# A change to a kernel

A Trainium2 kernel in raw Bass. Each change is traced through the code before it is run; then its result is given, and at the end why.

## The inputs

From the reference program:

~~~python
D_MODEL = 1024
BATCH = 1
SEQ = 256
DEPTH = 2
N_EVEN = (DEPTH + 1) // 2
N_ODD = DEPTH // 2
N_Q_HEADS = 8
N_KV_HEADS = 2
HEAD_DIM = 64
Q_GROUP = N_Q_HEADS // N_KV_HEADS
WINDOW = 128
ATTN_BLOCK = 128
ALIBI_MAX = 8.0
CONV_WIDTH_B = D_MODEL // 2
CONV_GROUPS_B = 8
CONV_K_B = 3
Q_DIM = N_Q_HEADS * HEAD_DIM
KV_DIM = N_KV_HEADS * HEAD_DIM
EVEN_IN = Q_DIM + 2 * KV_DIM + 3 * CONV_WIDTH_B
EVEN_MIX = Q_DIM + CONV_WIDTH_B
EVEN_SPLITS = (Q_DIM, Q_DIM + KV_DIM, Q_DIM + 2 * KV_DIM, Q_DIM + 2 * KV_DIM + CONV_WIDTH_B, Q_DIM + 2 * KV_DIM + 2 * CONV_WIDTH_B)
LRU_WIDTH = D_MODEL
LRU_HEADS = 8
LRU_HEAD_DIM = LRU_WIDTH // LRU_HEADS
CONV_K_C = 4
LRU_C = 8.0
D_FF = (D_MODEL * 7) // 2
N_EXPERTS = 8
TOP_K = 2
MOE_BLOCK = 128
NORM_EPS = 1e-6
NEG_INF = -1e30
ROPE_THETA = 10000.0
Q_BLOCK = 128
BIG = 1e9
NSA_HEADS = 8
NSA_KV_GROUPS = 2
NSA_HEADS_PER_GROUP = NSA_HEADS // NSA_KV_GROUPS
CMP_BLOCK = 32
CMP_STRIDE = 16
CMP_HIDDEN = 256
SLC_BLOCK = 64
SLC_TOPK = 16
def setup_inputs(seed=0):
    out = dict(first_inputs(seed))
    for name, value in second_inputs(seed + 1).items():
        if name != "x":
            out[name + "_2"] = value
    return out
def setup_inputs(seed=0):
    import zlib
    import numpy as np
    out = dict(_drawn_inputs(seed))
    spreads = {}
    factors = {'hy_q_gain': 6.118,
     'hy_k_gain': 2.854,
     'rg_gate_a_b': 50.456,
     'rg_gate_x_b': 28.748,
     'cmp_pos_k_2': 32.298,
     'cmp_pos_v_2': 3.238,
     'diff_lk1_2': 5.555,
     'diff_lk2_2': 8.0,
     'sgu_norm_2': 7.964,
     'b_merge_2': 8.0,
     'hy_sinks': 8.0,
     'diff_subln_2': 2.954}
    for name, (base, spread) in spreads.items():
        noise = np.random.default_rng([zlib.crc32(name.encode()), seed]).standard_normal(out[name].shape)
        drawn = base * np.exp(spread * noise) if base else spread * noise
        out[name] = __import__('jax').numpy.asarray(drawn.astype(out[name].dtype))
    for name, factor in factors.items():
        out[name] = (out[name] * factor).astype(out[name].dtype)
    return out
~~~

## The kernel

This version passes the check below. Parts that the changes do not touch are left out, as marked.

~~~python
import math
from contextlib import ExitStack
import concourse.bass as bass
import numpy as np
from concourse import mybir
SEQ, D, KT = 256, 1024, 8
F_DENSE, F_SECOND, F_EXPERT, EXPERTS = 3584, 2816, 3584, 8
COLS = [("norm", 64), ("qk_gain", 2), ("hy_conv", 12), ("rg_conv", 32), ("rg_cb", 8), ("rg_ab", 8),
        ("rg_xb", 8), ("rg_lam", 8), ("router", 64), ("pos_kv", 64), ("cmp_w2", 512), ("b_merge", 48),
        ("sgu_b", 8), ("subln", 2)]
CONSTS = [("ident", 128), ("triu", 128), ("iota", 128), ("block", 8), ("cmp01", 32), ("cmpadd", 32),
          ("freq", 32)]
# ... lines 13 to 27 left out
    at, out = 0, {}
# ... lines 29 to 32 left out
class Signals:
# ... lines 34 to 40 left out
    def mark(self, name, *key, by=1):
        group = SEMAPHORE.get(name, name)
        n = self.count[group] = self.count.get(group, 0) + by
        if key:
            assert self.walked or (name, key) not in self.value, (name, key)
            self.value[name, key] = (name, n)
        return self.sem(name), by
    def also(self, name, key, other):
        self.value[name, key] = (other, self.count[SEMAPHORE.get(other, other)])
    def at(self, name, *key):
        if not self.walked and (name, key) not in self.value:
            return self.sem(name), 1
        other, n = self.value[name, key]
        return self.sem(other), n
    def now(self, name):
        return self.sem(name), self.count.get(SEMAPHORE.get(name, name), 0)
class Walk:
    def then_inc(self, sem, by):
        return self
# ... lines 60 to 63 left out
    def wait_ge(self, sem, value):
        if self.passed.get(sem.num, 0) < value:
            self.passed[sem.num] = value
            if self.real is not None:
                self.real.wait_ge(sem, value)
# ... lines 69 to 72 left out
    def activation(self, *a, **k):
        return self.real.activation(*a, **k) if self.real else WALK
# ... lines 75 to 78 left out
    def tensor_tensor(self, *a):
        return self.real.tensor_tensor(*a) if self.real else WALK
    def tensor_scalar(self, *a):
        return self.real.tensor_scalar(*a) if self.real else WALK
    def scalar_tensor_tensor(self, *a):
        return self.real.scalar_tensor_tensor(*a) if self.real else WALK
# ... lines 85 to 94 left out
    def dma_start(self, *a):
        return self.real.dma_start(*a) if self.real else WALK
class Unit:
# ... lines 98 to 106 left out
    def rows(self, h):
        J = self.shape[1]
        return slice(J * h // self.parts, J * (h + 1) // self.parts)
# ... lines 110 to 116 left out
def two_block_kernel(nc, A, out):
# ... lines 118 to 120 left out
    MUL, ADD, SUB, MAX, MIN, EQ = ALU.mult, ALU.add, ALU.subtract, ALU.max, ALU.min, ALU.is_equal
# ... lines 122 to 125 left out
    with ctx:
        sg = Signals(lambda name: ctx.enter_context(nc.semaphore(name)))
        mark, at, now, also = sg.mark, sg.at, sg.now, sg.also
        class Area:
            def __init__(self, at, tag):
                self.at, self.tag = at, tag
            def __call__(self, name, shape, dtype=F32):
# ... lines 133 to 135 left out
                t = nc.alloc_sbuf_tensor_at(f"{self.tag}_{name}", shape, dtype, offset=self.at)
# ... lines 137 to 144 left out
        x = low("x", [128, 2, D])
# ... lines 146 to 156 left out
        nv = low("nv", [128, 2, 4])
# ... lines 158 to 161 left out
        ARENA = low.at + 128
# ... lines 163 to 170 left out
        raw_at = [nc.alloc_sbuf_tensor_at(f"raw_{i}", [128, 2048], F32, offset=a)
                  for i, a in enumerate((ARENA + 24576, ARENA + 32768, LAST))]
# ... lines 173 to 204 left out
        def swiglu_units(tag, F, wg, wu, wd, first_down=None):
            chunks = cut(F)
            def down_units(f):
                f0, n = chunks[f]
                for i in range(n // 256):
                    add(f"{tag}.d{f}.{i}", rows_of(wd, f0 + 256 * i, f0 + 256 * i + 256, 0, D))
            for f, (f0, n) in enumerate(chunks):
                for kind, w in (("g", wg), ("u", wu)):
                    if n == 512:
                        pair(f"{tag}.{kind}{f}", w, f0, 512)
                    else:
                        add(f"{tag}.{kind}{f}.0", rows_of(w, 0, D, f0, f0 + 256))
# ... lines 217 to 224 left out
        add("hy.kv.0", rows_of(w, 0, D, 512, 768))
        for name, f0 in (("c", 1280), ("u", 1792), ("b", 768)):
            turned_pair(f"hy.{name}", w, f0)
        for i in (2, 3, 0, 1):
            add(f"hy.o.{i}", rows_of(A["hy_w_out"][0], 256 * i, 256 * i + 256, 0, D))
# ... lines 230 to 233 left out
        add("rg.y0.0", rows_of(w, 0, D, 0, 256))
        add("rg.g", A["rg_gates"].rearrange("h i j -> i h j"), False)
        add("rg.y0.1", rows_of(w, 0, D, 256, 512))
        turned_pair("rg.y1", w, 512)
        for i in range(4):
            add(f"rg.o.{i}", rows_of(A["rg_w_out"][0], 256 * i, 256 * i + 256, 0, D))
# ... lines 240 to 244 left out
        for l in range(2):
# ... lines 246 to 259 left out
            for i in range(4):
                add(f"s{l}.o.{i}", rows_of(A["w_out_2"][l], 256 * i, 256 * i + 256, 0, D))
# ... lines 262 to 279 left out
        def sync_weights(e, first, last):
            for u in units[first:last]:
                if u.before is None:
                    for s in u.slot.opened:
                        e.wait_ge(*at(*s))
                elif u.before.split:
                    e.wait_ge(*at("lo", u.before.name, u.before.parts - 1))
                else:
                    e.wait_ge(*at("used", u.before.name))
                e.dma_start(u.raw, u.src).then_inc(sg.sem(f"raw{u.slot.i}"), 16)
        def load(e, name, dst, src):
            e.dma_start(dst, src).then_inc(*mark(f"d_{name}", "in", by=16))
# ... lines 292 to 356 left out
        class Project:
            def __init__(self, key, names, i, n, *freed):
                self.key, self.tiles, self.i, self.n, self.freed = key, tiles(names), i, n, freed
            def go(self, e, tb, a=0, b=KT):
                for q in range(a, b):
                    if q == 0:
                        open_bank(e, 4 + tb, *[(*f, tb) for f in self.freed])
                    u, j = self.tiles[q]
                    s = slice(128 * tb, 128 * tb + 128)
                    e.wait_ge(*at("hTl", self.i, tb, q))
                    natural(e, [(AB[tb][:, 0:self.n], 0, self.n)], hTh[:, q, s], hTl[:, q, s], u, j, q == 0, q == 7,
                            tb == 1 and j == u.shape[1] - 1, (*self.key, tb) if q == 7 else None)
# ... lines 369 to 372 left out
            def go(self, e, f, a=0, b=None):
                y = f // 2
                two = len(self.units) == 2
                u = self.units[y if two else 0]
                o = AB[y][:, 256 * (f % 2):256 * (f % 2) + 256]
                end = f % 2 if two else f == 3
                for q in range(a, self.width if b is None else b):
                    if q == 0 and f % 2 == 0:
                        open_bank(e, 4 + y, *[(*g, y) for g in self.freed])
                    stop = q == self.width - 1
                    turned(e, o, self.hi[:, q, :], self.lo[:, q, :], u, q, 128 * (f % 2 if two else f), q == 0, stop,
                           stop and end, (*self.key, y) if stop and f % 2 else None)
# ... lines 385 to 413 left out
        def act_x(e, i, tb, n):
            e.wait_ge(*at("turned", "x", i, tb, n))
            for z in range(4):
                q = 4 * n + z
                t = e.activation(hTh[:, q, 128 * tb:128 * tb + 128], turns["x", i, tb, n][:, z * 128:z * 128 + 128],
                                 AF.Identity, scale=k("norm", 8 * i + q, 1))
            t.then_inc(*mark("hTh", i, tb, n))
        def act_sq(e, i, tb, n):
            e.wait_ge(*x_ready(i, tb, n))
            e.wait_ge(*now("sq"))
            e.activation(junk[:, :], x[:, tb, n * 512:n * 512 + 512], AF.Square,
                         accum_out=ss[:, tb, n:n + 1]).then_inc(*mark("sq", i, tb, n))
        def dve_x(e, i, tb, n):
            e.wait_ge(*at("hTh", i, tb, n))
            for z in range(4):
                q = 4 * n + z
                s = slice(128 * tb, 128 * tb + 128)
# ... lines 431 to 433 left out
        def dve_residual(e, i, tb, n):
            s = x[:, tb, n * 512:n * 512 + 512]
            e.wait_ge(*at("sum", "down", i, tb, n))
            e.tensor_tensor(s, s, ACC[2 * tb + n][:, :], ADD).then_inc(*mark("x", i, tb, n))
        def rsqrt(e, v, w, u, scalar):
            e.wait_ge(*now("step"))
            e.tensor_scalar(w.bitcast(I32), v.bitcast(I32), -0.5, float(0x5f3759df), MUL, ADD).then_inc(*mark("step"))
# ... lines 441 to 443 left out
                    e.scalar_tensor_tensor(u, w, v, w, MUL, MUL).then_inc(*mark("step"))
                else:
                    e.tensor_tensor(u, w, w, MUL).then_inc(*mark("step"))
                    e.wait_ge(*now("step"))
                    e.tensor_tensor(u, u, v, MUL).then_inc(*mark("step"))
                e.wait_ge(*now("step"))
                e.scalar_tensor_tensor(w, u, m, w, SUB, MUL).then_inc(*mark("step"))
            e.wait_ge(*now("step"))
        def r(i, tb, which=0):
            return rs[:, i % 2, tb, which:which + 1]
        def dve_root(e, i, tb):
            v, w, u = (nv[:, tb, y:y + 1] for y in range(3))
            for n in range(2):
                e.wait_ge(*at("sq", i, tb, n))
            e.scalar_tensor_tensor(v, ss[:, tb, 0:1], ss[:, tb, 1:2], num[:, 0:1], ADD, ADD).then_inc(*mark("step"))
            rsqrt(e, v, w, u, True)
        def dve_norm(e, i, tb):
            dve_root(e, i, tb)
            e.tensor_tensor(rs[:, i % 2, tb, :], num[:, 8:11], nv[:, tb, 1:2].to_broadcast([128, 3]),
                            MUL).then_inc(*mark("norm", i, tb))
        def act_boundary(e, i, d0, d1):
# ... lines 465 to 467 left out
            act_sq(e, i, 0, 0)
            act_sq(e, i, 0, 1)
            act_x(e, i, 1, 0)
            act_x(e, i, 1, 1)
            act_sq(e, i, 1, 0)
            act_sq(e, i, 1, 1)
            hi_after(e, d1)
        def dve_boundary(e, i, d0, d1):
            dve_residual(e, i, 0, 0)
            dve_residual(e, i, 0, 1)
            dve_x(e, i, 0, 0)
            dve_x(e, i, 0, 1)
            dve_residual(e, i, 1, 0)
            lo_after(e, d0, 0)
            dve_residual(e, i, 1, 1)
# ... lines 483 to 508 left out
        def act_keep(e, dst, key, i, tb, name, *nkey, which=0, func=AF.Identity, cols=slice(0, 512)):
            e.wait_ge(*at("sum", *key, tb))
            e.wait_ge(*at("norm", i, tb))
            e.activation(dst, AB[tb][:, cols], func, scale=r(i, tb, which)).then_inc(*mark(name, *nkey, tb))
        m = Area(ARENA, "hy")
# ... lines 514 to 532 left out
        on = m("on", [128, 2, 512])
# ... lines 534 to 590 left out
                    t = e.matmul(ACC[3][:, 64 * h:64 * h + 64], pT[z % 3][:, i * 128:i * 128 + 128],
                                 vn[:, s, h // 4, :], start=s == 0, stop=s == tb)
            t.then_inc(*mark("hy_av", z))
        def dve_hy_sink(e, tb):
            e.wait_ge(*at("hy_top", 5 if tb else 1))
            e.tensor_tensor(es[:, tb, :], nm[:, tb, :], nsink[:, :], SUB).then_inc(*mark("hy_sink", tb))
        def act_hy_sink(e, tb):
            e.wait_ge(*at("hy_sink", tb))
            e.activation(es[:, tb, :], es[:, tb, :], AF.Exp).then_inc(*mark("hy_es", tb))
        def dve_hy_o(e, tb):
            e.wait_ge(*at("hy_es", tb))
            e.tensor_tensor(den[:, tb, :], den[:, tb, :], es[:, tb, :], ADD).then_inc(*mark("step"))
            e.wait_ge(*now("step"))
            e.reciprocal(den[:, tb, :], den[:, tb, :]).then_inc(*mark("step"))
            e.wait_ge(*now("step"))
            e.wait_ge(*at("hy_av", 5 if tb else 1))
            e.tensor_tensor(by_head(on[:, tb, :]), by_head(ACC[3][:, :]),
                            den[:, tb, :].unsqueeze(2).to_broadcast([128, 8, 64]), MUL).then_inc(*mark("hy_o", tb))
        def pe_hy_oT(e, tb):
            e.wait_ge(*at("hy_o", tb))
            turn4(e, ("hy_o", tb), [on[:, tb, i * 128:i * 128 + 128] for i in range(4)], ("hy_mTl", "o", tb))
        def act_hy_oT(e, tb):
            e.wait_ge(*at("turned", "hy_o", tb))
            e.copy(mTh[:, 0:4, tb * 128:tb * 128 + 128], blocks4(turns["hy_o", tb][:, :])).then_inc(
                *mark("hy_mTh", "o", tb))
        def dve_hy_oT(e, tb):
            e.wait_ge(*at("hy_mTh", "o", tb))
            s = slice(tb * 128, tb * 128 + 128)
            e.tensor_tensor(mTl[:, 0:4, s], blocks4(turns["hy_o", tb][:, :]), mTh[:, 0:4, s].bitcast(F32),
                            SUB).then_inc(*mark("hy_mTl", "o", tb))
        def pe_idle(e, n):
            for _ in range(n):
                e.matmul(ACC[3][:, 0:128], ones[:, :], ones[:, :], start=True, stop=True)
        def pe_hy(e):
            e.wait_ge(*at("const", "all"))
            pe_idle(e, 8)
            e.wait_ge(*at("d_ident", "in"))
            pe_x(e, 0, 0, 0)
            pe_idle(e, 2)
# ... lines 630 to 639 stand in the diff
            pe_row(e, 0, 0)
            kv.go(e, 1)
            f = Features(("hy_c",), ["hy.c.0", "hy.c.1"], hTh, hTl, KT, ("hy_c",))
            f.go(e, 0)
            pe_row(e, 0, 1)
            f.go(e, 1)
            f.go(e, 2)
            for tb in range(2):
                e.wait_ge(*at("hy_qn", tb))
                turn4(e, ("hy_q", tb), [qn[:, tb, i * 128:i * 128 + 128] for i in range(4)], ("hy_qT", tb))
                e.wait_ge(*at("hy_kd", tb))
                turn4(e, ("hy_k", tb), [kd[:, tb, g, :, :].rearrange("p a d -> p (a d)") for g in range(2)],
                      ("hy_kT", tb))
                f.go(e, 3, 4 * tb, 4 * tb + 4)
            pe_hy_scores(e, 0)
            f = Features(("hy_u",), ["hy.u.0", "hy.u.1"], hTh, hTl, KT, ("hy_cu",))
            f.go(e, 0)
            pe_hy_scores(e, 1)
            pe_hy_scores(e, 2)
            f.go(e, 1)
            pe_hy_pT(e, 0)
            pe_hy_scores(e, 3)
            f.go(e, 2)
            pe_hy_av(e, 0)
            pe_hy_pT(e, 1)
            pe_hy_scores(e, 4)
            f.go(e, 3)
            pe_hy_av(e, 1)
            pe_hy_pT(e, 2)
            pe_hy_scores(e, 5)
            f = Features(("hy_b",), ["hy.b.0", "hy.b.1"], hTh, hTl, KT, ("hy_bc",))
            f.go(e, 0)
            pe_hy_pT(e, 3)
            pe_hy_oT(e, 0)
            f.go(e, 1)
            pe_hy_av(e, 2)
            pe_hy_pT(e, 4)
            f.go(e, 2)
            pe_hy_av(e, 3)
# ... lines 679 to 681 left out
            def mixed(q, tb):
                s = slice(tb * 128, tb * 128 + 128)
# ... lines 684 to 696 left out
        def act_hy(e):
            e.wait_ge(*at("const", "all"))
            e.activation(nv[:, 0, 3:4], num[:, 0:1], AF.Identity)
# ... lines 700 to 704 left out
            act_sq(e, 0, 0, 0)
            act_sq(e, 0, 0, 1)
# ... lines 707 to 709 left out
            act_sq(e, 0, 1, 0)
            act_sq(e, 0, 1, 1)
# ... lines 712 to 717 left out
            for tb in range(2):
                act_keep(e, sq[:, tb, 512:640], ("hy_kv",), 0, tb, "hy_kk", func=AF.Square, cols=slice(0, 128))
                act_keep(e, kn[:, tb, :, :].rearrange("p g d -> p (g d)"), ("hy_kv",), 0, tb, "hy_k", cols=slice(0, 128))
                act_keep(e, vn[:, tb, :, :].rearrange("p g d -> p (g d)"), ("hy_kv",), 0, tb, "hy_v",
                         cols=slice(128, 256))
# ... lines 723 to 726 left out
            for tb in range(2):
                e.wait_ge(*at("turned", "hy_q", tb))
                e.activation(qT[:, :, tb * 128:tb * 128 + 128], blocks4(turns["hy_q", tb][:, :]), AF.Identity,
                             scale=gq[:, 0:1]).then_inc(*mark("hy_qT", tb))
# ... lines 731 to 747 left out
            e.activation(rope_cs[:, :, 1, 0:32], an[:, :, :], AF.Sin, scale=-1.0)
            e.activation(rope_cs[:, :, 1, 32:64], an[:, :, :], AF.Sin)
            e.wait_ge(*at("angle", 1))
            e.activation(rope_cs[:, :, 0, 0:32], n_[:, :, :], AF.Sin, bias=num[:, 2:3], scale=-1.0)
            e.activation(rope_cs[:, :, 0, 32:64], n_[:, :, :], AF.Sin, bias=num[:, 2:3],
                         scale=-1.0).then_inc(*mark("rope", "all"))
# ... lines 754 to 760 left out
            e.tensor_reduce(sums[:, 10 * tb + h0:10 * tb + h1], by_head(sq[:, tb, a:b]), AX.X, ADD).then_inc(*mark("step"))
        def dve_hy_heads(e):
            e.wait_ge(*now("step"))
            e.tensor_scalar(sums[:, :], sums[:, :], 1.0, 64 * EPS, MUL, ADD).then_inc(*mark("step"))
# ... lines 765 to 794 left out
                    e.wait_ge(sg.sem("step"), sg.count["step"] - 1)
# ... lines 796 to 810 left out
        def dve_hy(e):
            e.memset(ones[:, :], 1.0)
            for i, v in enumerate((D * EPS, 64 * EPS, math.pi / 2, 128 * EPS, 512 * EPS, 1e-30, 0, 0, -1 / 256, -1 / 512,
# ... lines 814 to 899 left out
            e.tensor_copy(pf[:, :], pi_[:, :]).then_inc(*mark("step"))
# ... lines 901 to 905 left out
                e.tensor_scalar(n_[:, :, :], (an if op == MUL else n_)[:, :, :], s, None, op).then_inc(*mark("step"))
                e.wait_ge(*now("step"))
            for part in (6.28125, 0.0019350051879882812, 3.019916050561733e-07):
                e.scalar_tensor_tensor(an[:, :, :], n_[:, :, :], -part, an[:, :, :], MUL, ADD).then_inc(*mark("step"))
# ... lines 910 to 913 left out
        class Swiglu:
# ... lines 915 to 944 left out
                        for q, tb in down(e, self.names("d", f - 1), stat(f - 1), f == 1, False, ("x", self.i + 1)):
                            e.wait_ge(*at("Tl", self.tag, f - 1, tb))
                            if (q, tb) == (1, 0):
                                self.pe_turn(e, f, 1)
                for tb, n_half, n, q in down_last(e, self.names("d", end), stat(end), self.i + 1):
                    e.wait_ge(*at("Tl", self.tag, end, tb))
                    if self.i < 7 and (tb, n_half, n, q) == (1, 0, 0, 0):
                        pe_x(e, self.i + 1, 0, 0)
                    if self.i < 7 and (tb, n_half, n, q) == (1, 0, 1, 0):
                        pe_x(e, self.i + 1, 0, 1)
            def act_Th(self, e, f, tb):
                w = self.chunks[f][1]
                e.wait_ge(*at("turned", "h", self.tag, f, tb))
                e.copy(f_T[f % 2][0][:, 0:w // 128, tb * 128:tb * 128 + 128],
                       blocks4(turns["h", self.tag, f, tb][:, 0:w])).then_inc(*mark("Th", self.tag, f, tb))
            def act(self, e):
                end = len(self.chunks) - 1
                for f, (f0, w) in enumerate(self.chunks):
                    g, u = self.names("g", f), self.names("u", f)
                    if f == 1:
                        self.act_Th(e, 0, 1)
                    for tb in range(2):
                        if f:
                            e.wait_ge(*at("prod", self.tag, f - 1, tb))
                        act_keep(e, f_g[:, tb, 0:w], ("gate", self.tag, f), self.i, tb, "silu", self.tag, f, func=AF.Silu,
                                 cols=slice(0, w))
                        if tb or len(g) == 2:
                            hi_after(e, g[min(tb, len(g) - 1)])
                    if len(u) == 2:
                        hi_after(e, u[0])
                    self.act_Th(e, f, 0)
                    hi_after(e, u[-1])
                    if f:
                        self.act_Th(e, f, 1)
                        hi_after(e, self.names("d", f - 1)[-1])
                    if self.i == 1 and f == 2:
                        e.wait_ge(*at("softplus", 0))
                        e.activation(le, le, AF.Exp, scale=-1.0).then_inc(*mark("rg_le", "all"))
                i, d = self.i + 1, self.names("d", end)
                if i < 8:
# ... lines 985 to 992 stand in the diff
                e.wait_ge(*at("silu", self.tag, f, tb))
                e.wait_ge(*at("norm", self.i, tb))
                if f:
                    e.wait_ge(*at("turned", "h", self.tag, f - 1, tb))
                e.scalar_tensor_tensor(f_h[:, tb, 0:w], AB[tb][:, 0:w], r(self.i, tb), f_g[:, tb, 0:w], MUL,
                                       MUL).then_inc(*mark("prod", self.tag, f, tb))
            def dve_Tl(self, e, f, tb):
                w = self.chunks[f][1]
                s = slice(tb * 128, tb * 128 + 128)
                th, tl = f_T[f % 2]
                e.wait_ge(*at("Th", self.tag, f, tb))
                e.tensor_tensor(tl[:, 0:w // 128, s], blocks4(turns["h", self.tag, f, tb][:, 0:w]),
                                th[:, 0:w // 128, s].bitcast(F32), SUB).then_inc(*mark("Tl", self.tag, f, tb))
            def dve(self, e):
                end = len(self.chunks) - 1
                for f, (f0, w) in enumerate(self.chunks):
                    g, u = self.names("g", f), self.names("u", f)
                    if f == 1:
                        self.dve_Tl(e, 0, 1)
                    lo_after(e, g[-1])
                    self.dve_prod(e, f, 0)
                    if len(u) == 2:
                        lo_after(e, u[0])
                    if f == 0:
                        self.dve_prod(e, f, 1)
                        self.dve_Tl(e, f, 0)
                    else:
                        self.dve_Tl(e, f, 0)
                        self.dve_prod(e, f, 1)
                    lo_after(e, u[-1])
                    if f:
                        self.dve_Tl(e, f, 1)
                        lo_after(e, self.names("d", f - 1)[-1])
                    if self.i == 1 and f in (1, 3, 4):
                        (dve_softplus_in, dve_softplus_series, dve_softplus)[(1, 3, 4).index(f)](e)
                i, d = self.i + 1, self.names("d", end)
                if i < 8:
# ... lines 1030 to 1038 stand in the diff
        yh = m("yh", [128, 8, SEQ], R)
        xT = m("xT", [128, 8, 260])
        xc = m("xc", [128, 8, SEQ])
        m.at += 2048
        ra = m("ra", [128, 8, SEQ])
        rgs = m("sm", [128, 8, 8])
        m = Area(LAST, "rgt")
        gi = m("gi", [128, 8, SEQ])
        yl = m("yl", [128, 8, SEQ], R)
        lz, le, ls, ls2, lp, sp4, sp8 = (rgs[:, i, :] for i in range(7))
        def x0_rows(tb):
            return yb[:, 2 * tb:2 * tb + 2, :].rearrange("p a b -> p (a b)")
        def pe_rg_xT(e, tb):
            e.wait_ge(*at("rg_x0", tb))
            turn4(e, ("rg_x0", tb), [x0_rows(tb)[:, 128 * i:128 * i + 128] for i in range(4)], ("rg_x0T", tb))
        def pe_rg_gate(e, h):
            b = turn_bank(e, ("rg_gate", h), ("rg_gi", h))
            e.wait_ge(*landed(named["rg.g"]))
            e.wait_ge(*at("rg_xc", h))
            for y in range(2):
                t = e.matmul(b[:, 256 * y:256 * y + 256], named["rg.g"].raw[:, 8 * y + h, :], xc[:, h, :], start=True,
                             stop=True)
            t.then_inc(*mark("gate_sum", h))
            if h == 7:
                also("used", ("rg.g",), "gate_sum")
        def pe_rg(e):
            f = Project(("rg_x0",), ["rg.x0.0", "rg.x0.1"], 2, 512, ("rg_x0",))
            pe_begin(e, f, 2)
            f.go(e, 1, 0, 6)
            pe_rg_xT(e, 0)
            f.go(e, 1, 6)
            pe_row(e, 2, 0)
            f = Features(("rg_x1",), ["rg.x1.0", "rg.x1.1"], hTh, hTl, KT, ("rg_x1T",))
            f.go(e, 0, 0, 4)
            pe_rg_xT(e, 1)
            pe_row(e, 2, 1)
            f.go(e, 0, 4)
            f.go(e, 1)
            f.go(e, 2)
            pe_rg_gate(e, 0)
# ... lines 1079 to 1105 left out
        def act_rg_gate(e, h):
# ... lines 1107 to 1112 left out
            e.activation(qs[:, h, :], ra[:, h, :], AF.Tanh, scale=sp4[:, h:h + 1]).then_inc(*mark("rg_qs", h))
# ... lines 1114 to 1120 left out
        def act_rg(e):
# ... lines 1122 to 1135 left out
            for h in range(8):
                e.wait_ge(*at("rg_qs", h))
                e.activation(ra[:, h, :], ra[:, h, :], AF.Exp, scale=sp8[:, h:h + 1]).then_inc(*mark("rg_a", h))
# ... lines 1139 to 1162 left out
            e.tensor_scalar(ls, le, 2.0, None, ADD).then_inc(*mark("step"))
# ... lines 1164 to 1166 left out
            e.tensor_tensor(ls, ls, le, MUL).then_inc(*mark("step"))
            e.wait_ge(*now("step"))
            e.tensor_tensor(ls2, ls, ls, MUL).then_inc(*mark("step"))
            e.wait_ge(*now("step"))
            e.tensor_scalar(lp, ls2, 1 / 17, 1 / 15, MUL, ADD).then_inc(*mark("step"))
# ... lines 1172 to 1175 left out
                e.tensor_tensor(lp, lp, ls2, MUL).then_inc(*mark("step"))
                e.wait_ge(*now("step"))
                e.tensor_scalar(lp, lp, 1 / q, None, ADD).then_inc(*mark("step"))
# ... lines 1179 to 1181 left out
            e.tensor_tensor(lp, lp, ls, MUL).then_inc(*mark("step"))
            e.tensor_scalar(lz, lz, 0.0, 4.0, MAX, MUL).then_inc(*mark("step"))
            e.wait_ge(*now("step"))
            e.scalar_tensor_tensor(sp4, lp, 8.0, lz, MUL, ADD).then_inc(*mark("step"))
# ... lines 1186 to 1212 left out
        def dve_rg_gated(e, g):
            f = slice(4 * g, 4 * g + 4)
# ... lines 1215 to 1217 left out
        def dve_rg_scan(e, g):
            f0, f1 = 4 * g, 4 * g + 4
            f = slice(f0, f1)
# ... lines 1221 to 1224 left out
            e.scalar_tensor_tensor(qs[:, f, :], ra[:, f, :], 1.0, qs[:, f, :], ADD, MUL).then_inc(*mark("step"))
# ... lines 1226 to 1230 left out
            e.tensor_tensor(gi[:, f, :], gi[:, f, :], qs[:, f, :], MUL).then_inc(*mark("step"))
            e.wait_ge(*now("step"))
            e.tensor_tensor_scan(line(qs), line(ra), line(gi), 0.0, MUL, ADD).then_inc(*mark("scan", g))
        def dve_rg_m(e, i):
            s = slice(2 * i, 2 * i + 2)
# ... lines 1236 to 1238 left out
        def dve_rg_yl(e, i):
            s = slice(2 * i, 2 * i + 2)
# ... lines 1241 to 1283 left out
        m = Area(ARENA, "moe")
        hh = m("hh", [128, 2, D], R)
        hl = m("hl", [128, 2, D], R)
        S1 = m("S", [128, 2, D], R)
        xh1 = m("xh1", [128, KT, SEQ], R)
        xl1 = m("xl1", [128, KT, SEQ], R)
        hf = nc.alloc_sbuf_tensor_at("moe_hf", [128, D], F32, offset=229344 - 4096)
        grow = nc.alloc_sbuf_tensor_at("moe_grow", [128, D], F32, offset=229344 - 8192)
        ST = m("ST", [128, 2, SEQ], R)
        hT32 = nc.alloc_sbuf_tensor_at("moe_hT32", [128, KT, SEQ], F32, offset=m.at)
        eyh = m("yh", [128, D], R)
        eyl = m("yl", [128, D], R)
# ... lines 1296 to 1333 left out
        def pe_gather(e, p, q):
# ... lines 1335 to 1339 left out
            for i in range(2):
                s = slice(128 * (2 * q + i), 128 * (2 * q + i) + 128)
# ... lines 1342 to 1375 left out
        def act_route(e):
            act_sq(e, 3, 0, 0)
            act_hT32(e, 0, 0)
            act_sq(e, 3, 0, 1)
            act_hT32(e, 0, 1)
            act_sq(e, 3, 1, 0)
# ... lines 1382 to 1385 left out
            act_sq(e, 3, 1, 1)
# ... lines 1387 to 1404 left out
        def dve_hf(e, tb, n):
            s = slice(512 * n, 512 * n + 512)
# ... lines 1407 to 1412 left out
        def dve_hl(e, tb, n):
            s = slice(512 * n, 512 * n + 512)
            e.wait_ge(*at("hh", tb, n))
            e.tensor_tensor(hl[:, tb, s], hf[:, s], hh[:, tb, s].bitcast(F32), SUB).then_inc(*mark("hl", tb, n))
        def dve_rstd(e, tb):
            dve_root(e, 3, tb)
            e.tensor_scalar(rs[:, 1, tb, 0:1], nv[:, tb, 1:2], -1 / 256, None, MUL).then_inc(*mark("rstd", tb))
# ... lines 1420 to 1425 left out
        def dve_route(e):
            dve_residual(e, 3, 0, 0)
            dve_residual(e, 3, 0, 1)
# ... lines 1429 to 1431 left out
            dve_residual(e, 3, 1, 0)
            dve_hl(e, 0, 0)
            dve_residual(e, 3, 1, 1)
# ... lines 1435 to 1443 left out
                e.tensor_tensor(meq[:, y], mL, by8(mtop[:, :, y]), EQ).then_inc(*mark("step"))
            e.tensor_tensor(mnth[:, 1, :], mtop[:, :, 0], mtop[:, :, 1], EQ).then_inc(*mark("step"))
# ... lines 1446 to 1448 left out
            e.tensor_scalar(mnth[:, 1, :], mnth[:, 1, :], 1.0, None, ADD).then_inc(*mark("step"))
            e.wait_ge(*now("step"))
            for y in range(2):
                e.tensor_tensor(mmask[:, y], mcs[:, y], by8(mnth[:, y]), EQ).then_inc(*mark("step"))
            e.wait_ge(*now("step"))
            e.tensor_tensor(mmask, mmask, meq, MUL).then_inc(*mark("step"))
            e.wait_ge(*now("step"))
            e.tensor_tensor(Mb[:, :, :], mmask[:, 0], mmask[:, 1], ADD).then_inc(*mark("chosen", "all"))
            e.tensor_tensor(mM, mmask[:, 0], mmask[:, 1], ADD).then_inc(*mark("step"))
            e.tensor_tensor(mdiff, mtop[:, :, 1], mtop[:, :, 0], SUB).then_inc(*mark("step"))
# ... lines 1459 to 1463 left out
            e.tensor_reduce(mmax, posc[:, 16:24], AX.X, MAX).then_inc(*mark("step"))
# ... lines 1465 to 1479 left out
            e.tensor_scalar(msum, mexp, 1.0, None, ADD).then_inc(*mark("step"))
# ... lines 1481 to 1483 left out
            e.tensor_tensor(mg2, mexp, mrec, MUL).then_inc(*mark("step"))
            e.tensor_tensor(mt8, mmask[:, 0], by8(mrec), MUL).then_inc(*mark("step"))
            e.wait_ge(*now("step"))
            e.tensor_tensor(mG, mmask[:, 1], by8(mg2), MUL).then_inc(*mark("step"))
# ... lines 1488 to 1493 left out
        def ov(name, shape, off):
            return nc.alloc_sbuf_tensor_at(f"ov_{name}", shape, F32, offset=off)
        ov_w = [ov(f"w{i}", [128, 512], top + 8704 + 2048 * i) for i in range(3)]
        ov_y = ov("y", [128, D], ARENA + 43008)
        ov_x = ov("x", [128, KT, 128], ARENA + 43008 + 4096)
# ... lines 1499 to 1607 left out
        def pe_gate_up(e, c_, kind, b, freed):
            x_, f = STEPS[c_]
            xh, xl = xgs[(x_ // 2) % 2]
            s = slice(128 * (x_ % 2), 128 * (x_ % 2) + 128)
# ... lines 1612 to 1621 left out
        def pe_down(e, c_):
            x_, f = STEPS[c_]
            a = 2 * (x_ % 2)
            s = slice(128 * (c_ % 2), 128 * (c_ % 2) + 128)
# ... lines 1626 to 1683 left out
        def act_expert_T(e, c_):
            s = slice(128 * (c_ % 2), 128 * (c_ % 2) + 128)
# ... lines 1686 to 1692 left out
        def act_moe(e):
# ... lines 1694 to 1729 left out
            act_sq(e, 4, 0, 0)
            act_sq(e, 4, 0, 1)
            act_x(e, 4, 1, 1)
            hi_after(e, "e7.d6.1")
            act_sq(e, 4, 1, 0)
            act_sq(e, 4, 1, 1)
# ... lines 1736 to 1742 left out
        def dve_expert_T(e, c_):
            s = slice(128 * (c_ % 2), 128 * (c_ % 2) + 128)
# ... lines 1745 to 1747 left out
        def dve_result(e, x_, n):
            s = slice(512 * n, 512 * n + 512)
# ... lines 1750 to 1809 left out
        class Second:
# ... lines 1811 to 1814 left out
            def __init__(self, l):
                self.l, self.i, self.tag = l, 4 + 2 * l, f"s{l}"
                tag = self.tag
                m = Area(ARENA, tag)
# ... lines 1819 to 1828 left out
                assert m.at <= ARENA + 24576
                self.gT = nc.alloc_sbuf_tensor_at(f"{tag}_gT", [128, 24, SEQ], F32, offset=ARENA)
                m.at = ARENA + 24576
# ... lines 1832 to 1848 left out
                self.G = nc.alloc_sbuf_tensor_at(f"{tag}_G", [128, 2, 16, 2, 16], F32, offset=end)
                self.wnat = nc.alloc_sbuf_tensor_at(f"{tag}_wnat", [128, 4, 128], F32, offset=end - 2048)
                self.lamr = nc.alloc_sbuf_tensor_at(f"{tag}_lamr", [128, 4, 64], F32, offset=end - 4096)
# ... lines 1852 to 2242 left out
            def act_kw(self, e, tb):
                e.wait_ge(*at("k_rot", self.l, 0, tb))
                act_keep(e, self.xs[tb][:, 0:128], self.k("kw"), self.i, tb, "kept", self.l, "kw", cols=slice(0, 128))
                e.activation(self.vs[:, tb, 1, :, :], by_head(AB[tb][:, 128:256]), AF.Identity,
                             scale=r(self.i, tb)).then_inc(*mark("vw", self.l, tb))
                e.activation(self.ga[:, tb, :, :], AB[tb][:, 256:280].rearrange("p (h b) -> p h b", b=3), AF.Tanh,
                             scale=r(self.i, tb, 1)).then_inc(*mark("gated_a", self.l, tb))
# ... lines 2250 to 2253 left out
            def act_p(self, e, z):
# ... lines 2255 to 2263 left out
                for j, h in enumerate(heads):
                    for kk in range(2):
                        s = slice(n * (2 * j + kk), n * (2 * j + kk) + n)
# ... lines 2267 to 2287 left out
            def act_oT(self, e, name, tb, dst):
# ... lines 2289 to 2291 left out
                if name == "b":
                    e.activation(d, s, AF.Identity, scale=self.subl).then_inc(*mark("oTh", self.l, name, tb))
                else:
                    e.copy(d, s).then_inc(*mark("oTh", self.l, name, tb))
            def act(self, e):
# ... lines 2297 to 2376 left out
                for z in range(6):
                    for y in range(2):
# ... lines 2379 to 2383 left out
                        for f in (4 * z + 2 * y, 4 * z + 2 * y + 1):
                            t = e.activation(self.gT[:, f, :], self.gT[:, f, :], AF.Tanh, bias=self.bmh[:, f:f + 1],
                                             scale=0.5)
# ... lines 2387 to 2395 left out
                for z in range(4):
                    e.wait_ge(*at("added", l, "b", z // 2, z % 2))
                    e.activation(self.mh[:, 2 * z:2 * z + 2, :], self.gT[:, 2 * z:2 * z + 2, :], AF.Identity,
                                 scale=0.5).then_inc(*mark("mh", l, z))
# ... lines 2400 to 2423 left out
                e.tensor_tensor(o, s3, cs(0, 0, 64), MUL).then_inc(*mark("step"))
                e.tensor_tensor(q[:, :, 0:32], s3[:, :, 32:64], cs(1, 0, 32), MUL).then_inc(*mark("step"))
                e.tensor_tensor(q[:, :, 32:64], s3[:, :, 0:32], cs(1, 32, 64), MUL).then_inc(*mark("step"))
# ... lines 2427 to 2471 left out
                e.tensor_tensor(lv[:, :, 0, :], lv[:, :, 0, :], lv[:, :, 1, :], MUL).then_inc(*mark("step"))
# ... lines 2473 to 2478 left out
                e.tensor_tensor(self.neglam[:, 0:1], self.lv2[:, 1:2], self.lv2[:, 0:1], SUB).then_inc(*mark("step"))
# ... lines 2480 to 2509 left out
                e.tensor_tensor(self.rg[:, tb], self.rg[:, tb], self.ga[:, tb, :, 1:3], MUL).then_inc(*mark("step"))
# ... lines 2511 to 2525 left out
                e.tensor_copy(self.t1[0:64, 0:256], bank[3][64:128, 0:256]).then_inc(*mark("step"))
# ... lines 2527 to 2536 left out
            def dve_kc(self, e):
                p = turns[self.k("kc")]
                e.wait_ge(*at("sum", *self.k("kc")))
                for a in range(2):
                    s = slice(64 * a, 64 * a + 64)
# ... lines 2542 to 2555 left out
                e.tensor_reduce(self.mc, L3, AX.X, MAX).then_inc(*mark("step"))
                e.wait_ge(*now("step"))
                e.tensor_tensor(L3, L3, self.mc.unsqueeze(2).to_broadcast([128, 16, 16]), SUB).then_inc(*mark("Lc_less", l))
            def dve_Lp(self, e):
                l = self.l
                e.wait_ge(*at("Lc_e", l))
                e.tensor_reduce(self.dc, self.Lc.rearrange("p t h n -> p (t h) n"), AX.X, ADD).then_inc(*mark("step"))
# ... lines 2563 to 2570 left out
                for tb in range(2):
                    s = slice(8 * tb, 8 * tb + 8)
# ... lines 2573 to 2604 left out
                    e.tensor_scalar(w1, w1, self.denb[:, tb, h, 1:2], None, MUL).then_inc(*mark("step"))
# ... lines 2606 to 2617 left out
                e.tensor_scalar(self.sv, self.sv, 1.0, 128 * EPS, MUL, ADD).then_inc(*mark("step"))
# ... lines 2619 to 2625 left out
                e.tensor_scalar(v, self.ssv[:, 0:2], 1.0, 512 * EPS, MUL, ADD).then_inc(*mark("step"))
# ... lines 2627 to 2637 left out
            def dve_gT(self, e, z, y):
                f = slice(4 * z + 2 * y, 4 * z + 2 * y + 2)
# ... lines 2640 to 2642 left out
            def dve_oT(self, e, name, tb, dst):
                e.wait_ge(*at("oTh", self.l, name, tb))
                s = slice(128 * tb, 128 * tb + 128)
# ... lines 2646 to 2660 left out
            def dve_ml(self, e, z):
                s = slice(2 * z, 2 * z + 2)
# ... lines 2663 to 2665 left out
            def dve(self, e):
# ... lines 2667 to 2738 left out
                lo_after(e, f"{tag}.vb.0")
                self.dve_pT(e, 11)
                lo_after(e, f"{tag}.vb.1")
                self.dve_o(e, 1)
                self.dve_dtop(e, 0)
                self.dve_dw(e, 0)
                self.dve_dtop(e, 1)
                lo_after(e, f"{tag}.u.0")
                self.dve_dpT(e, 0)
                self.dve_dw(e, 1)
                self.dve_ob(e, 0)
                lo_after(e, f"{tag}.u.1")
                self.dve_dpT(e, 1)
                self.dve_dtop(e, 2)
                self.dve_dw(e, 2)
                lo_after(e, f"{tag}.v.0")
                self.dve_dpT(e, 2)
                lo_after(e, f"{tag}.v.1")
                self.dve_ob(e, 1)
                for z in range(6):
                    for y in range(2):
                        if z == 2:
                            self.dve_z(e, 2 * y)
                            self.dve_z(e, 2 * y + 1)
                        if (z, y) == (5, 1):
                            self.dve_oT(e, "a", 0, self.oT0)
                            self.dve_oT(e, "a", 1, self.oT0)
                        self.dve_gT(e, z, y)
                        lo_after(e, f"{tag}.m{z}.{y}")
                        if (z, y) == (0, 1):
                            self.dve_zv(e)
                for name, nxt, dst in (("a", "c", hTh), ("c", "b", hTl), ("b", None, None)):
                    for half in range(2):
                        for y in range(2):
                            if half == 0 and nxt:
                                self.dve_oT(e, nxt, y, dst)
                            self.dve_merge(e, name, half, y)
                            if name == "b":
                                self.dve_ml(e, 2 * half + y)
                        lo_after(e, f"{tag}.b{name}.{half}")
# ... lines 2779 to 2793 stand in the diff
            done["turns"] = 0
            holds.clear()
            pe_hy(e)
            first.pe(e)
            pe_rg(e)
            pe_moe(e)
            for attn, ffn_ in blocks:
                attn.pe(e)
                ffn_.pe(e)
        def scalar_program(e):
            done["hi"] = 0
            act_hy(e)
            first.act(e)
            act_rg(e)
            act_moe(e)
            for attn, ffn_ in blocks:
                attn.act(e)
                ffn_.act(e)
        def vector_program(e):
            done["lo"] = 0
            dve_hy(e)
            first.dve(e)
            dve_rg(e)
            dve_moe(e)
            for attn, ffn_ in blocks:
                attn.dve(e)
                ffn_.dve(e)
        routed = next(u.i for u in units if u.before and u.before.split and u.before.s > named["e0.u0.0"].s)
        def sync_program(e):
            n_ident, n_norm = CON["ident"][1], COL["qk_gain"][1]
            load(e, "x00", x[:, 0, 0:512], A["x"][0, 0:128, 0:512])
# ... lines 2825 to 2834 stand in the diff
            where_over(e, sync_overflow)
            sync_weights(e, routed, len(units))
            for tb in range(2):
# ... lines 2838 to 2844 stand in the diff
        def pool_program(e):
            for tb in range(2):
                for n in range(2):
                    e.wait_ge(*at(f"d_x{tb}{n}", "in"))
            load(e, "masks", masks[:, :], A["masks"])
            load(e, "sinks", nsink[:, :], all_rows(A["hy_sinks"][0]))
            load(e, "pos", pi_[:, :], A["positions_2"])
            e.wait_ge(*at("x", 2, 1, 1))
            load(e, "grow", grow[:, :], all_rows(A["norm_ffn"][1]))
            for l in range(2):
                e.wait_ge(*at("x", 4 + 2 * l, 1, 1))
                load(e, f"lam{l}", blocks[l][0].lamr[:, :, :], all_rows(A["lams"][l]))
                load(e, f"w{l}", blocks[l][0].wnat[:, :, :], A["sgu_w_2"][l].rearrange("g t s -> t g s"))
                load(e, f"sgn{l}", blocks[l][0].sgn[:, :], all_rows(A["sgu_norm_2"][l]))
            e.wait_ge(*at("x", 7, 1, 1))
            load(e, "fin", fin[:, :], all_rows(A["final_norm_2"]))
        for program in (tensor_program, vector_program, scalar_program, sync_program, pool_program):
            program(Engine())
        sg.count, sg.walked = {}, True
        with nc.Block() as block:
            @block.tensor
            def _(e):
                tensor_program(Engine(e))
            @block.vector
            def _(e):
                vector_program(Engine(e))
            @block.scalar
            def _(e):
                scalar_program(Engine(e))
            @block.sync
            def _(e):
                sync_program(Engine(e))
            @block.gpsimd
            def _(e):
                pool_program(Engine(e))
_WHOLE = ["x", "norm_ffn", "hy_w_in", "hy_sinks", "hy_w_out", "rg_w_in", "rg_w_out", "ffn_w_gate", "ffn_w_up",
          "ffn_w_down", "moe_w_gate", "moe_w_up", "moe_w_down", "w_in_2", "cmp_k_w1_2", "cmp_v_w1_2", "sgu_norm_2",
          "sgu_w_2", "w_branch_a_2", "w_branch_b_2", "w_branch_c_2", "w_merge_2", "w_out_2", "w_ffn1_2", "w_ffn3_2",
          "w_ffn2_2", "final_norm_2"]
def _constants():
# ... lines 2885 to 2926 left out
def kernel(**inputs):
# ... lines 2928 to 2941 left out
    out = nc.dram_tensor("out_y", (1, SEQ, D), mybir.dt.float32, kind="ExternalOutput").ap()
# ... lines 2943 to 2945 left out
~~~

## The check

Each version is built for the chip and then run in the instruction-level simulator with its race detector on. The run must end, and the outputs must be finite and agree with the reference within bounds. A version can fail by a data race, a semaphore race, a deadlock, NaN or inf, wrong values, a read of memory that it has not written, or a refusal by the build. The simulator fills memory that was never written with NaN and refuses most reads of bytes that still belong to an earlier tile.

## Change 1, to the kernel above

~~~diff
--- before.py
+++ after.py
@@ -630,10 +630,10 @@
             pe_x(e, 0, 0, 1)
             pe_idle(e, 6)
             q = Project(("hy_q",), [f"hy.q.{i}" for i in range(3)], 0, 512, ("hy_q",))
-            q.go(e, 0, 0, 4)
+            q.go(e, 0, 0, 6)
             pe_x(e, 0, 1, 0)
             pe_x(e, 0, 1, 1)
-            q.go(e, 0, 4)
+            q.go(e, 0, 6)
             q.go(e, 1)
             kv = Project(("hy_kv",), ["hy.kv.0"], 0, 256, ("hy_v",))
             kv.go(e, 0)
@@ -985,8 +985,11 @@
                     act_boundary(e, i, *d)
                 else:
                     for tb in range(2):
-                        for n in range(2):
-                            act_sq(e, i, tb, n)
+                        act_sq(e, i, tb, 0)
+                        act_sq(e, i, tb, 1)
+                        act_final(e, tb, 0)
+                        if tb == 0:
+                            act_final(e, tb, 1)
             def dve_prod(self, e, f, tb):
                 w = self.chunks[f][1]
                 e.wait_ge(*at("sum", "up", self.tag, f, tb))
@@ -1030,9 +1033,13 @@
                     dve_boundary(e, i, *d)
                     return
                 for tb in range(2):
-                    dve_residual(e, i, tb, 0)
-                    dve_residual(e, i, tb, 1)
-                    dve_final(e, tb)
+                    for n in range(2):
+                        dve_residual(e, i, tb, n)
+                        dve_final_x(e, tb, n)
+                    dve_root(e, 8, tb)
+                    e.tensor_scalar(nv[:, tb, 1:2], nv[:, tb, 1:2], -1 / 256, None, MUL).then_inc(*mark("root", tb))
+                e.wait_ge(*at("root", 1))
+                e.tensor_scalar(fx(1, 1), fx(1, 1), nv[:, 1, 1:2], None, MUL).then_inc(*mark("final", 1, 1))
         m = Area(ARENA, "rg")
         yb = m("yb", [128, 8, SEQ])
         qs = m("qs", [128, 8, SEQ])
@@ -2779,15 +2786,18 @@
                 lo_after(e, f"{tag}.o.1")
                 dve_boundary(e, i + 1, f"{tag}.o.2", f"{tag}.o.3")
         fin = nc.alloc_sbuf_tensor_at("fin_grow", [128, D], F32, offset=ARENA)
-        def dve_final(e, tb):
-            if tb == 0:
-                e.wait_ge(*at("d_fin", "in"))
-                e.tensor_scalar(fin[:, :], fin[:, :], -1 / 256, None, MUL).then_inc(*mark("step"))
-            dve_root(e, 8, tb)
-            for n in range(2):
-                s = slice(512 * n, 512 * n + 512)
-                e.scalar_tensor_tensor(x[:, tb, s], x[:, tb, s], nv[:, tb, 1:2], fin[:, s], MUL,
-                                       MUL).then_inc(*mark("final", tb, n))
+        fxs = nc.alloc_sbuf_tensor_at("fin_x", [128, 2, D], F32, offset=ARENA + 4096)
+        def fx(tb, n):
+            return fxs[:, tb, 512 * n:512 * n + 512]
+        def dve_final_x(e, tb, n):
+            e.wait_ge(*at("d_fin", "in"))
+            e.wait_ge(*at("x", 8, tb, n))
+            e.tensor_tensor(fx(tb, n), x[:, tb, 512 * n:512 * n + 512], fin[:, 512 * n:512 * n + 512],
+                            MUL).then_inc(*mark("final_x", tb, n))
+        def act_final(e, tb, n):
+            e.wait_ge(*at("root", tb))
+            e.wait_ge(*at("final_x", tb, n))
+            e.activation(fx(tb, n), fx(tb, n), AF.Identity, scale=nv[:, tb, 1:2]).then_inc(*mark("final", tb, n))
         first = Swiglu("f0", F_DENSE, 1)
         blocks = [(Second(l), Swiglu(f"s{l}.f", F_SECOND, 5 + 2 * l)) for l in range(2)]
         def tensor_program(e):
@@ -2825,10 +2835,10 @@
             load(e, "x01", x[:, 0, 512:1024], A["x"][0, 0:128, 512:1024])
             load(e, "ident", cst[:, 0:n_ident], A["consts"][:, 0:n_ident])
             load(e, "norms", col[:, 0:n_norm], A["cols"][:, 0:n_norm])
-            sync_weights(e, 0, 2)
+            sync_weights(e, 0, 3)
             for n in range(2):
                 load(e, f"x1{n}", x[:, 1, 512 * n:512 * n + 512], A["x"][0, 128:256, 512 * n:512 * n + 512])
-            sync_weights(e, 2, 4)
+            sync_weights(e, 3, 4)
             load(e, "col", col[:, n_norm:ncols], A["cols"][:, n_norm:ncols])
             load(e, "cst", cst[:, n_ident:ncons], A["consts"][:, n_ident:ncons])
             sync_weights(e, 4, routed)
@@ -2838,7 +2848,7 @@
                 for n in range(2):
                     s = slice(512 * n, 512 * n + 512)
                     e.wait_ge(*at("final", tb, n))
-                    e.dma_start(out[0, 128 * tb:128 * tb + 128, s], x[:, tb, s]).then_inc(*mark(f"out{tb}{n}", "out", by=16))
+                    e.dma_start(out[0, 128 * tb:128 * tb + 128, s], fx(tb, n)).then_inc(*mark(f"out{tb}{n}", "out", by=16))
             for tb in range(2):
                 for n in range(2):
                     e.wait_ge(*at(f"out{tb}{n}", "out"))
~~~

### Trace

**1. The hunks, in order.**
- `pe_hy`: the split of `q.go(e, 0, ...)` moves from 4 to 6. It touches bank `AB[0]`, the `hTh`/`hTl` slices 4 and 5, and the `hy.q.*` units.
- `Swiglu.act`, i = 8: the two squares per half are followed by `act_final(tb, 0)`, and for tb = 0 also by `act_final(0, 1)`.
- `Swiglu.dve`, i = 8: each residual is followed by `dve_final_x`, then `dve_root`, a scale marked `root`, and one last in-place scale marked `final, 1, 1`.
- Definitions: `fxs` is [128, 2, 1024] F32 at ARENA + 4096, 8192 bytes per partition. `fin` is no longer scaled.
- `sync_program`: the third weight unit is loaded before the second half of x. The output DMAs read `fx(tb, n)`.

**2. The earlier projection.** Could PE wait for something that needs `pe_x(e, 0, 1, 0)`? For q = 4 and 5 it waits on `at("hTl", 0, 0, q)`, which belongs to tb = 0, and `pe_x(e, 0, 0, 1)` has already been issued. It also needs the split weights of those two k tiles. If ACT turned to them only after its `act_x` of tb = 1, there would be a cycle. The deciding ACT lines, 707 to 709 and 712 to 717, are left out, as are the DVE lines and the tile sizes of `hy.q.0` to `hy.q.2`. A deadlock is possible here, but the printed lines do not show one.

**3. The load order.** `sync_weights(e, 0, 3)` followed by `sync_weights(e, 3, 4)` covers units 0 to 3 once each, as 0–2 and 2–4 did. Does unit 2 wait on anything that needs x1? Its wait is either on `slot.opened` or on a predecessor. The definition of the slot ring is left out. Pool waits on all four x loads, but these only come later, so nothing printed closes a cycle.

**4. Arithmetic of the tail.** Is the factor kept? Before, the output was x · nv · (fin · −1/256). Now `dve_final_x` writes x · fin, and nv is multiplied by −1/256 before the last product. The factor and sign are the same, and `dve_rstd` applies the same −1/256 to the same root. Only rounding changes.

**5. Memory of `fxs`.** It covers ARENA + 4096 to ARENA + 12288, while `fin` ends at ARENA + 4096, so the two do not overlap. The `raw_at` buffers start at ARENA + 24576. The last printed tenant is `gT` of `Second`, whose use ends before the residual of block 7, and DVE reaches `dve_final_x` only after `at("sum", "down", 8, ...)` has been met through `dve_residual`. The places of `f_g`, `f_h` and `f_T` are left out. No printed line shows an overlap.

**6. DVE against ACT, tb = 0.** DVE runs residual 00, final_x 00, residual 01, final_x 01, then `dve_root(e, 8, 0)`, which waits for `sq` 8,0,0 and 8,0,1. ACT has issued those squares before `act_final(e, 0, 0)`, whose waits are on `root` 0 and `final_x` 0,0. There is no cycle. `act_final` reads `nv[:, 0, 1:2]`. The next root writes `nv[:, 1, ...]`, so that scalar is not overwritten. For tb = 1, ACT squares x after both finals of tb = 0, and DVE's root 1 waits for those squares.

**7. The last DVE scale.** It reads `nv[:, 1, 1:2]` after `e.wait_ge(*at("root", 1))`, so the scalar is ordered. It also reads `fx(1, 1)`, written by final_x 1,1 with no direct wait. The Trainium skill's VectorE page warns that the drain alone does not protect a dependent read, and that a semaphore or one intervening DVE op does. Here the whole root chain with its `step` waits lies in between, and `root` 1 belongs to a later instruction of the same strict FIFO. ACT never touches `fx(1, 1)`, because its loop calls `act_final(e, 1, 0)` only. The data is ordered.

**8. The counts of `final`.** Who increments it now? `act_final` does, with `.then_inc(*mark("final", tb, n))`, on ACT. The last scale does, with `.then_inc(*mark("final", 1, 1))`, on DVE. `mark` takes one count per group: `n = self.count[group] = self.count.get(group, 0) + by`, and `sg.sem(name)` depends on the name, not on the engine. The programs are walked as tensor, vector, scalar. The DVE mark is therefore counted first:
- `final` 1,1 (DVE): value 1
- `final` 0,0 (ACT): value 2
- `final` 0,1 (ACT): value 3
- `final` 1,0 (ACT): value 4

The second walk restarts the counts in the same engine order, so these values stand. A mapping through `SEMAPHORE` would rename the group but could not separate two marks of the same name.

**9. Which increments arrive.** DVE's increment needs root 1, hence `sq` 8,1,0 and 8,1,1, which ACT issues after finals 0,0 and 0,1. ACT is strict FIFO. The first two increments are therefore ACT's for tb = 0. After root 1, ACT's final 1,0 and DVE's final 1,1 run on two engines with nothing between them. Either may be the third increment.

**10. The waits in `sync_program`.** Output 0,0 waits for 2, which is met once ACT has done both parts of tb = 0. Output 0,1 waits for 3, which is met by either final 1,0 or final 1,1. Output 1,0 waits for 4, when all four are done. Output 1,1 waits for 1, which is already passed. Does a DMA read early? At 2 and at 3 the tb = 0 data is finished, and at 4 everything is. The bytes sent are right on both orders, so there is neither a data race nor a wrong value here. The wait for 3 is still one that different increments on unordered engines can meet. Before the change all four marks were on DVE, in one order.

**11. Output and ending.** The output DMAs read `fx`, which is SBUF F32, and each completion is marked separately by 16. The ACT and DVE operands are in SBUF and have a legal dtype, with a [128, 1] scalar. Four increments arrive and the highest wait is 4, so the tail does not hang.

**12. Weighing.** The arithmetic and the data order of the tail hold. The hidden ACT order around `hy.q` leaves a deadlock possible, and the hidden buffers leave an overlap possible, but neither is shown. The shared `final` semaphore is shown in full: two engines increment it without order, and the wait for 3 can be met by either. That pair is unordered on every schedule, so the race detector is expected to report a semaphore race.

Verdict before the run: it fails with a semaphore race (chance of passing: 10 in 100).

### Result

The version failed with a semaphore race.

~~~text
SemaphoreRace: SP (I-30005) waits for semaphore $170 final >= 3, which can be met by DVE (I-22507) (incremented it to 3) and also by Activation (I-26188) (incremented it to 4): on hardware the wait may pass after either.
~~~

## Trying a fix

Steps 8 to 10 found it: the DVE scale of `fx(1, 1)` and ACT's `act_final(e, 1, 0)` both raise `final`, so SP's wait for 3, meant for `final` 0,1, can be met by either. The DVE mark needs its own semaphore.

~~~diff
--- before.py
+++ after.py
@@ -1040,5 +1040,6 @@
                     e.tensor_scalar(nv[:, tb, 1:2], nv[:, tb, 1:2], -1 / 256, None, MUL).then_inc(*mark("root", tb))
                 e.wait_ge(*at("root", 1))
-                e.tensor_scalar(fx(1, 1), fx(1, 1), nv[:, 1, 1:2], None, MUL).then_inc(*mark("final", 1, 1))
+                e.tensor_scalar(fx(1, 1), fx(1, 1), nv[:, 1, 1:2], None, MUL).then_inc(*mark("final_dve", 1, 1))
+                also("final", (1, 1), "final_dve")
         m = Area(ARENA, "rg")
         yb = m("yb", [128, 8, SEQ])
~~~

`final` now counts ACT's three marks only, so SP waits for 1, 2 and 3 in ACT's order. `also` sends the lookup of `final` 1,1 to `final_dve` at 1, raised by DVE alone, in both walks. One more semaphore is used. The risks left are a data race that the first message hid, over `fxs` and the left-out buffers, and the unprinted body of `sem`. Chance of passing: 85 in 100.

The patched version passed the check.

The run confirms that separate semaphores for ACT's three marks and DVE's scale clear the race, and that no data race lay behind it in the simulator; the patched version was not run on a chip. The patch cures the ambiguity and orders nothing new between ACT and DVE. It costs one semaphore and takes back no part of the change. The forecast's worry over `fxs` rested on left-out lines.

## Why change 1 failed

The rule comes from the message: a wait must not be one that unordered increments can each meet. Before the change all four `final` marks stood on DVE, whose one order protected every wait.

By the code a chip would send the right bytes even unpatched: whichever engine raises the third increment, both tb = 0 parts are done, and output 1,1 is issued after the wait for all four.

The trace in hindsight. Steps 8 to 10 decided it and hold. Steps 2, 3 and 5 rested on left-out ACT lines, the slot ring and the buffer places. The patched version keeps the `hy.q` split, the load order and `fxs`, and it passed, so in the simulator the possible deadlock and overlap did not appear. It also keeps the in-place scale of `fx(1, 1)` that step 7 found ordered.

To carry over. When some marks of a shared semaphore move to another engine, recount the values in walk order and work out which increments reach each wait's count. An increment that the wait does not count is safe when it is ordered after the wait, or after the increments that the wait counts; with neither order it is a race if it can meet the wait in place of one of them. Then check separately which data is finished at that count, since that decides whether a chip is harmed.
